# A change to a kernel

A Trainium2 kernel in Tile. Each change is traced through the code before it is run; then its result is given, and at the end why.

## The inputs

From the reference program:

~~~python
D_MODEL = 1024
BATCH = 1
SEQ = 512
DEPTH = 1
N_META = 16
A_HEADS = 4
A_DK = 64
A_DV = 2 * A_DK
B_HEADS = 4
B_DQ = 128
B_DC = 256
B_DV = 128
IDX_HEADS = 8
IDX_DIM = 64
IDX_TOPK_MAX = 256
REL_BUCKETS = 32
REL_MAX_DIST = 128
N_BIAS_HEADS = A_HEADS + B_HEADS
D_FF = 2816
Q_BLOCK = 128
EPS = 1e-6
A_SCALE = A_DK ** -0.5
B_SCALE = B_DC ** -0.5
IN_SIZES = (
    A_HEADS * 2 * A_DK,
    A_HEADS * 2 * A_DK,
    A_HEADS * A_DV,
    B_HEADS * B_DQ,
    B_DC,
    IDX_HEADS * IDX_DIM,
    IDX_DIM,
    IDX_HEADS,
)
N_IN = sum(IN_SIZES)
IN_SPLITS = [int(v) for v in np.cumsum(IN_SIZES)[:-1]]
D_MIX = A_HEADS * A_DV + B_HEADS * B_DV
kernel_name = 'hymba_diffattn_dsa_macaron'
_drawn_inputs = setup_inputs
def setup_inputs(seed: int = 0) -> dict:
    key = jax.random.key(seed)
    ks = jax.random.split(key, 32)
    f32 = jnp.float32
    def nrm(k, shape, scale):
        return jax.random.normal(k, shape, f32) * scale
    def gain(k, shape):
        return 1.0 + 0.02 * jax.random.normal(k, shape, f32)
    L = DEPTH
    return {
        'x': nrm(ks[0], (BATCH, SEQ, D_MODEL), 1.0),
        'meta_tokens': nrm(ks[1], (N_META, D_MODEL), 1.0),
        'rel_bias': nrm(ks[2], (REL_BUCKETS, N_BIAS_HEADS), 0.1),
        'ffn1_norm': gain(ks[3], (L, D_MODEL)),
        'ffn1_w_gate': nrm(ks[4], (L, D_MODEL, D_FF), D_MODEL ** -0.5),
        'ffn1_w_up': nrm(ks[5], (L, D_MODEL, D_FF), D_MODEL ** -0.5),
        'ffn1_w_down': nrm(ks[6], (L, D_FF, D_MODEL), D_FF ** -0.5),
        'mix_norm': gain(ks[7], (L, D_MODEL)),
        'w_in': nrm(ks[8], (L, D_MODEL, N_IN), D_MODEL ** -0.5),
        'a_q_norm': gain(ks[9], (L, A_DK)),
        'a_k_norm': gain(ks[10], (L, A_DK)),
        'a_lambda_q1': nrm(ks[11], (L, A_DK), 0.1),
        'a_lambda_k1': nrm(ks[12], (L, A_DK), 0.1),
        'a_lambda_q2': nrm(ks[13], (L, A_DK), 0.1),
        'a_lambda_k2': nrm(ks[14], (L, A_DK), 0.1),
        'a_subln': gain(ks[15], (L, A_DV)),
        'b_kv_norm': gain(ks[16], (L, B_DC)),
        'b_w_uk': nrm(ks[17], (L, B_HEADS, B_DQ, B_DC), B_DQ ** -0.5),
        'b_q_norm': gain(ks[18], (L, B_DC)),
        'b_w_uv': nrm(ks[19], (L, B_HEADS, B_DC, B_DV), B_DC ** -0.5),
        'w_out': nrm(ks[20], (L, D_MIX, D_MODEL), D_MIX ** -0.5),
        'ffn2_norm': gain(ks[21], (L, D_MODEL)),
        'ffn2_w_gate': nrm(ks[22], (L, D_MODEL, D_FF), D_MODEL ** -0.5),
        'ffn2_w_up': nrm(ks[23], (L, D_MODEL, D_FF), D_MODEL ** -0.5),
        'ffn2_w_down': nrm(ks[24], (L, D_FF, D_MODEL), D_FF ** -0.5),
    }
def setup_inputs(seed=0):
    import zlib
    import numpy as np
    out = dict(_drawn_inputs(seed))
    spreads = {}
    factors = {'ffn1_norm': 4.708,
     'mix_norm': 2.72,
     'a_q_norm': 5.233,
     'a_k_norm': 5.195,
     'a_lambda_k2': 3.114,
     'a_subln': 36.935,
     'b_kv_norm': 8.0,
     'b_q_norm': 8.0,
     'ffn2_norm': 22.063,
     'rel_bias': 5.934,
     'a_lambda_k1': 2.895}
    for name, (base, spread) in spreads.items():
        noise = np.random.default_rng([zlib.crc32(name.encode()), seed]).standard_normal(out[name].shape)
        drawn = base * np.exp(spread * noise) if base else spread * noise
        out[name] = __import__('jax').numpy.asarray(drawn.astype(out[name].dtype))
    for name, factor in factors.items():
        out[name] = (out[name] * factor).astype(out[name].dtype)
    return out
~~~

## The kernel

This version passes the check below. Parts that the changes do not touch are left out, as marked.

~~~python
import math
from contextlib import ExitStack, nullcontext
import numpy as np
import concourse.bass as bass
import concourse.tile as tile
from concourse import mybir
from concourse.act_sets import SETS
from concourse.masks import make_identity
from concourse._compat import with_exitstack
F32 = mybir.dt.float32
F32R = mybir.dt.float32r
AF = mybir.ActivationFunctionType
OP = mybir.AluOpType
AX = mybir.AxisListType
P = 128
D = 1024
KC = D // P
DFF = 2816
NF = DFF // P
SEQ = 512
META = 16
T = SEQ + META
NQ = SEQ // P
A_H = 4
DK = 64
B_H = 4
DC = 256
I_H = 8
I_D = 64
TOPK = min(256, SEQ // 4)
EPS = 1e-6
BIG = 1e30
BUCKETS = 32
MAX_DIST = 128
ETAB = T + P
LOG_EXP = [i for i, x in enumerate(SETS) if x.name == "natural_log_exp_and_others"][0]
LAM_INIT = 0.8 - 0.6 * math.exp(-0.3 * 0)
WSLOT = 4 * 264
PRM = {}
MARK = lambda label: None
O_QA, O_KA, O_VA, O_QB, O_CKV, O_IQ, O_IK, O_IW = 0, 512, 1024, 1536, 2048, 2304, 2816, 2880
G_F1, G_MIX, G_F2, G_SUB, G_BQ, G_AQ, G_AK, G_N = 0, 8, 16, 24, 25, 27, 28, 29
def f32(ap):
    return ap.bitcast(F32)
def kts(t):
    return META + P * (t + 1)
class Weights:
    def __init__(self, nc, pool, blocks):
        self.nc, self.pool, self.blocks = nc, pool, blocks
        self.raw, self.parts = {}, {}
        self.low = nc.vector
        self.limit = len(blocks)
        self.nload = self.nconv = self.nget = 0
    def load(self, parts=1):
        i = self.nload
        if i >= min(len(self.blocks), self.limit):
            return
        self.nload += 1
        b = self.blocks[i]
        t = self.pool.tile([P, WSLOT], F32, tag="raw", bufs=3, name=f"wr{i}")
        w = b.shape[1] // parts
        for x in range(parts):
            self.nc.sync.dma_start(t[:, x * w: (x + 1) * w], b[:, x * w: (x + 1) * w])
        self.raw[i] = t
    def conv(self, low=None, parts=1):
        i = self.nconv
        if i >= len(self.blocks):
            return
        while self.nload <= i:
            self.load()
        self.nconv += 1
        n = self.blocks[i].shape[1]
        r = self.raw.pop(i)
        hi = self.pool.tile([P, WSLOT], F32R, tag="whi", bufs=2, name=f"wh{i}")
        lo = self.pool.tile([P, WSLOT], F32R, tag="wlo", bufs=2, name=f"wl{i}")
        w = n // parts
        for x in range(parts):
            c = slice(x * w, (x + 1) * w)
            self.nc.scalar.activation(hi[:, c], r[:, c], AF.Copy)
            (low or self.low).tensor_sub(lo[:, c], r[:, c], f32(hi[:, c]))
        self.parts[i] = (hi, lo)
        self.load()
    def get(self, ahead=True):
        i = self.nget
        self.nget += 1
        while self.nconv <= i:
            self.conv()
        if ahead:
            while self.nconv <= i + 1 and self.nconv < len(self.blocks):
                self.conv()
        return self.parts.pop(i)
@with_exitstack
def layer(ctx: ExitStack, tc: tile.TileContext, xT, gcols, kvg, lamv, rel, onehot,
          w1g, w1u, w1d, w2g, w2u, w2d, win_t, win_n, win_c, uk, uv, wo, out):
    nc = tc.nc
    def at(name):
        o = PRM.get(name, 0)
        return tc.high_priority(offset=o) if o else nullcontext()
    def prm(name, d):
        return PRM.get(name, d)
    PE, V, A, G = nc.tensor, nc.vector, nc.scalar, nc.gpsimd
    pool = ctx.enter_context(tc.tile_pool(name="sb", bufs=1))
    wpool = ctx.enter_context(tc.tile_pool(name="wts", bufs=1))
    small = ctx.enter_context(tc.tile_pool(name="small", bufs=4))
    psum = ExitStack()
    def psum_pool(name):
        psum.close()
        return psum.enter_context(tc.tile_pool(name=name, bufs=1, space=bass.MemoryType.PSUM, reuse_waits="tile"))
    cur = [psum_pool("ps1")]
    dram = ctx.enter_context(tc.tile_pool(name="dram", bufs=1, space=bass.MemoryType.DRAM))
    def pa(name):
        return cur[0].tile([P, 2, 512], F32, tag="pa", bufs=3, name=name)
    def pb(name):
        return cur[0].tile([P, 512], F32, tag="pb", bufs=2, name=name)
    h0 = pool.tile([P, KC, T], F32, tag="h", name="h0")
    res = [h0]
    hg = pool.tile([P, 2 * KC * T], F32R, name="hg")
    hgh = hg[:, : KC * T].rearrange("p (c t) -> p c t", c=KC)
    hgl = hg[:, KC * T:].rearrange("p (c t) -> p c t", c=KC)
    AR = pool.tile([P, 2 * NF * T + 32], F32R, name="AR")
    FA = pool.tile([P, 6624], F32, name="FA")
    R = pool.tile([P, T], F32, name="R")
    sqr = pool.tile([P, 2, T], F32R, name="sqr")
    Rn = pool.tile([P, 5], F32, name="Rn")
    score_off = [0, 144, 144 + 272, 144 + 272 + 400]
    scores = [FA[:, score_off[t]: score_off[t] + kts(t)] for t in range(NQ)]
    sqs, vv = FA[:, 0:T], FA[:, T: 2 * T]
    TT = [FA[:, 1344 + i * T: 1344 + (i + 1) * T] for i in range(2)]
    tmp = [FA[:, 2400 + i * T: 2400 + (i + 1) * T] for i in range(6)]
    TB = [FA[:, 5568 + i * T: 5568 + (i + 1) * T] for i in range(2)]
# ... lines 131 to 148 left out
    ws = Weights(nc, wpool, blocks)
    gc = pool.tile([P, G_N], F32, name="gc")
    def log_exp_tables():
        ins = mybir.InstLoadActFuncSet(
            act_func_set_id=LOG_EXP, name=nc.get_next_instruction_name(),
            engine=mybir.EngineType.Activation, ins=[], outs=[])
        return tc.keep_in_program_order(A.add_instruction(ins))
# ... lines 156 to 164 left out
    ident = pool.tile([P, P], F32, name="ident")
    make_identity(nc, ident)
    onesr = pool.tile([P, P], F32R, name="onesr")
    epst = pool.tile([P, 1], F32, name="epst")
# ... lines 169 to 172 left out
    def rsqrt_start(o, ss, n):
        A.activation(o, ss, AF.Ln, scale=1.0 / n, bias=epst)
        A.activation(o, o, AF.Exp, scale=-0.5)
    def rsqrt_refine(o, ss, n, w):
        V.scalar_tensor_tensor(w, ss, n * EPS, o, op0=OP.add, op1=OP.mult)
        V.scalar_tensor_tensor(w, w, -0.5 / n, o, op0=OP.mult, op1=OP.mult)
        V.scalar_tensor_tensor(o, w, 1.5, o, op0=OP.add, op1=OP.mult)
    def rsqrt_small(ss, n):
        shp = [P, ss.shape[1]]
        y = small.tile(shp, F32, tag=f"ry{shp[1]}", bufs=2, name="ry")
        w = small.tile(shp, F32, tag=f"rw{shp[1]}", bufs=2, name="rw")
        rsqrt_start(y, ss, n)
        rsqrt_refine(y, ss, n, w)
        return y
    def halves(ap, n):
        return ap.rearrange("p (a b) -> p a b", a=2) if n > 512 else ap
    def split_h(m, goff, c0):
        g, h = gc[:, goff + m: goff + m + 1], res[0]
        A.activation(hgh[:, m, c0:], h[:, m, c0:], AF.Copy, scale=g)
        V.scalar_tensor_tensor(hgl[:, m, c0:], h[:, m, c0:], g, f32(hgh[:, m, c0:]),
                               op0=OP.mult, op1=OP.subtract)
    def square_h(m, c0, add):
        h = res[0]
        if m == 0:
            A.activation(sqs[:, c0:], h[:, m, c0:], AF.Square)
        else:
            t = TT[m % 2]
            A.activation(t[:, c0:], h[:, m, c0:], AF.Square)
            add.tensor_add(sqs[:, c0:], sqs[:, c0:], t[:, c0:])
    def rms_total(goff, c0):
        A.activation(sqr[:, 0, c0:], sqs[:, c0:], AF.Copy)
        V.tensor_sub(sqr[:, 1, c0:], sqs[:, c0:], f32(sqr[:, 0, c0:]))
        parts = [(0, T // 2), (T // 2, T)] if T - c0 > 512 else [(c0, T)]
        for a, b in parts:
            ps = pb("rms")[:, : b - a]
            for k in range(2):
                PE.matmul(ps, onesr, sqr[:, k, a:b], start=(k == 0), stop=(k == 1))
            rsqrt_start(R[:, a:b], ps, D)
            rsqrt_refine(R[:, a:b], ps, D, TT[0][:, a:b])
    kvgt = pool.tile([P, DC], F32, name="kvgt")
    lam = pool.tile([P, 1], F32, name="lam")
    gk = pool.tile([P, 1], F32, name="gk")
    gb = pool.tile([P, 2], F32, name="gb")
    gs = pool.tile([P, 1], F32, name="gs")
    dtab = dram.tile([I_H + 1, ETAB], F32, name="dtab")
    drep = dram.tile([I_H + 1, P, ETAB], F32, name="drep")
    oh = FA[:, 5568: 5568 + ETAB]
    rb = small.tile([BUCKETS + 1, I_H + 1], F32, tag="rb", bufs=1, name="rb")
# ... lines 221 to 225 left out
    G.dma_start(kvgt, bass.AP(tensor=kvg.tensor, offset=kvg.offset, ap=[[0, P], [1, DC]]))
    G.dma_start(lt, bass.AP(tensor=lamv.tensor, offset=lamv.offset, ap=[[0, P], [DK, 4], [1, DK]]))
    def mixer_constants():
        lsum = small.tile([P, 2], F32, tag="lsum", bufs=1, name="lsum")
        V.tensor_mul(lt[:, 0:2, :], lt[:, 0:2, :], lt[:, 2:4, :])
        V.reduce_sum(lsum, lt[:, 0:2, :], axis=AX.X)
        lexp = small.tile([P, 2], F32, tag="lexp", bufs=1, name="lexp")
        A.activation(lexp, lsum, AF.Exp)
        V.tensor_scalar(lam, lexp[:, 0:1], lexp[:, 1:2], LAM_INIT, op0=OP.subtract, op1=OP.add)
        V.tensor_scalar(gk, gc[:, G_AQ: G_AQ + 1], gc[:, G_AK: G_AK + 1], -(DK ** -0.5),
                        op0=OP.mult, op1=OP.mult)
        V.tensor_scalar_mul(gb, gc[:, G_BQ: G_BQ + 2], -(DC ** -0.5))
        V.tensor_scalar_mul(gs, gc[:, G_SUB: G_SUB + 1], 1.0 - LAM_INIT)
    def bias_table():
        ptab = pa("ptab")
        for i in range(2):
            PE.matmul(ptab[: I_H + 1, i, : ETAB // 2], rb,
                      oh[: BUCKETS + 1, i * (ETAB // 2): (i + 1) * (ETAB // 2)], start=True, stop=True)
        tabs = FA[:, 1344: 1344 + ETAB]
        A.activation(tabs[: I_H + 1, :].rearrange("p (a b) -> p a b", a=2), ptab[: I_H + 1, :, : ETAB // 2],
                     AF.Copy, scale=-1.0)
        G.dma_start(dtab, tabs[: I_H + 1, :])
        G.dma_start(drep, bass.AP(tensor=dtab.tensor, offset=dtab.offset,
                                  ap=[[ETAB, I_H + 1], [0, P], [1, ETAB]]))
    def load_bias(dst, hd):
        G.dma_start(dst, bass.AP(tensor=drep.tensor, offset=drep.offset + hd * P * ETAB + P - 1,
                                 ap=[[ETAB - 1, P], [1, T]]))
    def bias_win(tt, t):
        return tt[:, P * (NQ - 1 - t): T]
    ws.conv(parts=2)
# ... lines 256 to 267 left out
        def pv(ps):
            return ps[:, :, : T // 2] if n > 512 else ps[:, 0, :n]
        def mm(ps, wh, wl, nk, xh, xl, k0, ktot):
            wh = wh[:, : nk * P].rearrange("p (k m) -> p k m", k=nk)
            wl = wl[:, : nk * P].rearrange("p (k m) -> p k m", k=nk)
            for k in range(nk):
                kk = k0 + k
                for p_, (w, x) in enumerate(((wh, xh), (wh, xl), (wl, xh))):
                    for i, (a, b) in enumerate(cols):
                        PE.matmul(ps[:, i, : b - a], w[:, k, :], x[:, kk, a:b],
                                  start=(kk == 0 and p_ == 0), stop=(kk == ktot - 1 and p_ == 2))
# ... lines 279 to 305 left out
    hsave = dram.tile([P, KC, SEQ], F32, name="hsave")
    def post1(m):
        split_h(m, G_MIX, 0)
        square_h(m, 0, G)
        nc.sync.dma_start(hsave[:, m, :], h0[:, m, META:])
    MARK("ffn1")
    def after1():
        rms_total(G_F1, 0)
        with_tables.close()
# ... lines 315 to 318 left out
    SL = 4096
    slot = [AR[:, SL + i * 2080: SL + (i + 1) * 2080] for i in range(4)]
    kh, kl = [s[:, 0:T] for s in slot], [s[:, T: 2 * T] for s in slot]
    qh, ql = [s[:, 1056: 1568] for s in slot], [s[:, 1568: 2080] for s in slot]
    ikh, ikl = slot[3][:, 0:T], slot[3][:, T: 2 * T]
    qlh = [s[:, 0:1024].rearrange("p (c t) -> p c t", c=2) for s in slot]
    qll = [s[:, 1024:2048].rearrange("p (c t) -> p c t", c=2) for s in slot]
    VA = SL + 4 * 2080
    vah = AR[:, VA: VA + 2560].rearrange("p (j d) -> p j d", j=5)
    val = AR[:, VA + 2560: VA + 5120].rearrange("p (j d) -> p j d", j=5)
    CN = VA + 5120
    cnh = AR[:, CN: CN + 1280].rearrange("p (j d) -> p j d", j=5)
    cnl = AR[:, CN + 1280: CN + 2560].rearrange("p (j d) -> p j d", j=5)
    cth = AR[:, CN + 2560: CN + 3616].rearrange("p (c t) -> p c t", c=2)
    ctl = AR[:, CN + 3616: CN + 4672].rearrange("p (c t) -> p c t", c=2)
# ... lines 334 to 337 left out
    def tok(j):
        return (0, P) if j == 0 else (META + P * (j - 1), META + P * j)
    pe_q = []
    def fill(k):
        for _ in range(k):
            if pe_q:
                pe_q.pop(0)()
    def proj_t(ps, full, nfill=0):
        wh, wl = ws.get()
        wh = wh[:, :1024].rearrange("p (k m) -> p k m", k=KC)
        wl = wl[:, :1024].rearrange("p (k m) -> p k m", k=KC)
        cols = [(0, T // 2), (T // 2, T)] if full else [(META, T)]
        for k in range(KC):
            for p_, (w, x) in enumerate(((wh, hgh), (wh, hgl), (wl, hgh))):
                for i, (a, b) in enumerate(cols):
                    o = ps[:, i, : b - a] if full else ps[:, : b - a]
                    PE.matmul(o, w[:, k, :], x[:, k, a:b], start=(k == 0 and p_ == 0),
                              stop=(k == KC - 1 and p_ == 2))
            if nfill and k % nfill == nfill - 1:
                fill(1)
    def split_ps(hi, lo, src):
        A.activation(hi, src, AF.Copy)
        V.tensor_sub(lo, src, f32(hi))
    MARK("iq/ik")
    ws.low = G
    ws.limit = n_before_wo
# ... lines 364 to 366 left out
    wq = pool.tile([P, NQ, I_H], F32, name="wq")
    cau = TT[1]
    load_bias(cau, I_H)
    def natural(tiles, n, evac, nfill, mid=None):
        wn = [None, None]
        pts = {}
        for s in range(2):
# ... lines 374 to 378 left out
            for x, j in enumerate(tiles):
                if s == 0 and x % 2 == 0:
                    pts[x // 2] = pa("nat")
                ps = pts[x // 2][:, x % 2, :n]
                a, b = tok(j)
                for k in range(4):
                    kk = s * 4 + k
                    for p_, (w, xx) in enumerate(((wh, hgh), (wh, hgl), (wl, hgh))):
                        PE.matmul(ps, xx[:, kk, a:b], w[:, k, :], start=(kk == 0 and p_ == 0),
                                  stop=(kk == KC - 1 and p_ == 2))
                with at("nevac"):
                    if s == 1:
                        evac(x, j, ps)
                fill(nfill)
    def dots_unit(t, hd):
        c, b = hd // 2, 64 * (hd % 2)
        K = kts(t)
        parts = [(0, K)] if K <= 512 else [(0, K // 2), (K // 2, K)]
        for (u0, u1) in parts:
            ps = pb(f"dt{t}_{hd}")[:, : u1 - u0]
            with at("dotpe"):
                for p_, (l, r) in enumerate(((iqh, ikh), (iqh, ikl), (iql, ikh))):
                    PE.matmul(ps, l[c][b: b + 64, t * P: (t + 1) * P], r[b: b + 64, u0:u1],
                              start=(p_ == 0), stop=(p_ == 2))
            rl = tmp[hd % 2][:, u0:u1]
            with at("dota"):
                A.activation(rl, ps, AF.Relu, scale=I_D ** -0.5)
            sc = scores[t][:, u0:u1]
            with at("dotv"):
                if hd == 0:
                    V.scalar_tensor_tensor(sc, rl, wq[:, t, hd: hd + 1], bias_win(cau, t)[:, u0:u1],
                                           op0=OP.mult, op1=OP.add if t == 0 else OP.subtract)
                else:
                    V.scalar_tensor_tensor(sc, rl, wq[:, t, hd: hd + 1], sc, op0=OP.mult, op1=OP.add)
        if hd == I_H - 1:
            with tc.high_priority(offset=prm('topk', -1000)):
                if t == 0:
                    drop_lowest()
# ... lines 417 to 420 left out
    rlim = pool.tile([P, META], F32, name="rlim")
    G.memset(rlim, 3.3e38)
    G.affine_select(out=rlim, in_=rlim, pattern=[[-1, META]], compare_op=OP.is_ge, fill=-3.2e38,
                    base=META - TOPK, channel_multiplier=1)
    def drop_lowest():
        neg = small.tile([P, kts(0)], F32, tag="neg", bufs=1, name="neg")
        V.tensor_scalar_mul(neg, scores[0][:, ::-1], -1.0)
        for r in range(0, META, 8):
            m8 = small.tile([P, 8], F32, tag="m8", name="m8")
            V.max(m8, neg)
            V.tensor_tensor(m8, m8, rlim[:, r: r + 8], op=OP.min)
            V.match_replace(neg, m8, neg, -3e38)
        V.tensor_scalar(scores[0], neg[:, ::-1], -2e38, BIG, op0=OP.is_lt, op1=OP.mult)
    def topk_round(t):
        m8 = small.tile([P, 8], F32, tag="m8", name="m8")
        V.max(m8, scores[t])
        V.match_replace(scores[t], m8, scores[t], -3e38)
    def topk_mask(t):
        V.tensor_scalar(scores[t], scores[t], -2e38, BIG, op0=OP.is_gt, op1=OP.mult)
    css = small.tile([P, 5], F32, tag="css", bufs=1, name="css")
    craw = FA[:, 2400 + 2 * T: 2400 + 2 * T + 5 * DC].rearrange("p (j d) -> p j d", j=5)
    def ckv_evac(x, j, ps):
        rn = Rn[:, j: j + 1]
        if j > 0:
            V.tensor_scalar(wq[:, j - 1, :], ps[:, DC: DC + I_H], rn, rn, op0=OP.mult, op1=OP.mult)
            V.tensor_scalar_mul(wq[:, j - 1, :], wq[:, j - 1, :], I_H ** -0.5)
        A.activation(craw[:, j, :], ps[:, :DC], AF.Copy, scale=rn)
        sq = tmp[5][:, 0:DC]
        A.activation(sq, craw[:, j, :], AF.Square, accum_out=css[:, j: j + 1])
    def row_scales():
        rms_total(G_MIX, 0)
        pr = pb("rn")
        for j in range(5):
            a, b = tok(j)
            PE.transpose(pr[:, j * 32: (j + 1) * 32], R[:32, a:b], ident[:32, :32])
        V.tensor_copy(Rn, pr[:, : 160].rearrange("p (j c) -> p j c", j=5)[:, :, 0])
    def queue_dots(ts, hds):
        for t in ts:
            for hd in hds:
                pe_q.append(lambda t=t, hd=hd: dots_unit(t, hd))
    def ckv_norm():
        rc = rsqrt_small(css, DC)
        for j in range(5):
            V.scalar_tensor_tensor(craw[:, j, :], craw[:, j, :], rc[:, j: j + 1], kvgt,
                                   op0=OP.mult, op1=OP.mult)
        A.activation(cnh, craw, AF.Copy)
        V.tensor_sub(cnl, craw, f32(cnh))
    MARK("ckv")
    natural([1, 2, 3, 4, 0], DC + I_H, ckv_evac, 0, row_scales)
    load_bias(TT[0], 0)
    ps = pa("ik")
# ... lines 472 to 474 left out
    split_ps(ikh, ikl, tmp[0])
    dts = prm("dt", (3, 2, 1, 0))
    early = prm("early", 2)
    for c in range(4):
        ps = pa(f"iq{c}")[:, 0, :]
        proj_t(ps, False, prm("iqf", 1) if c > 1 else 0)
        split_ps(iqh[c], iql[c], ps)
        if c == 1:
            queue_dots(dts[:early], range(4))
    queue_dots(dts[:early], range(4, 8))
    queue_dots(dts[early:], range(8))
    if prm("ckvn", 0):
        ckv_norm()
    def ckv_finish():
        for c in range(2):
            transposes(lambda j, nr: craw[:nr, j, c * P: (c + 1) * P], cth[:, c, :], ctl[:, c, :], None)
    def transposes(src, dh, dl, gain, tiles=(0, 1, 2, 3, 4)):
        groups = [[0, 1, 2], [3, 4]] if 0 in tiles else [[1, 2, 3, 4]]
        pos = 0
        for g in groups:
            with at("hfpe"):
                pt = tr_bank()
                n = 0
                for j in g:
                    w = META if j == 0 else P
                    PE.transpose(pt[:, n: n + w], src(j, w), ident[:w, :w])
                    n += w
            if gain is None:
                split_ps(dh[:, pos: pos + n], dl[:, pos: pos + n], pt[:, :n])
            else:
                A.activation(dh[:, pos: pos + n], pt[:, :n], AF.Copy, scale=gain)
                V.scalar_tensor_tensor(dl[:, pos: pos + n], pt[:, :n], gain, f32(dh[:, pos: pos + n]),
                                       op0=OP.mult, op1=OP.subtract)
            pos += n
    tr_bank = lambda: pb("tr")
    kraw = craw
    kss = small.tile([P, 20], F32, tag="kss", bufs=1, name="kss")
    ncall = [0]
    def head_evac(x, j, ps):
        rn = Rn[:, j: j + 1]
        A.activation(kraw[:, x, :], ps, AF.Copy, scale=rn)
        sq = tmp[5][:, 0:DC]
        if ncall[0] in prm("cact", ()):
            for g in range(4):
                d = slice(g * DK, (g + 1) * DK)
                A.activation(sq[:, d], ps[:, d], AF.Square, scale=rn, accum_out=kss[:, 4 * x + g: 4 * x + g + 1])
        else:
            A.activation(sq, ps, AF.Square, scale=rn)
            V.reduce_sum(kss[:, 4 * x: 4 * x + 4], sq.rearrange("p (g d) -> p g d", g=4), axis=AX.X)
        ncall[0] += 1
    def heads_norm(nt):
        with at("hnorm"):
            rk = rsqrt_small(kss[:, : 4 * nt], DK)
            kv_ = kraw[:, :nt, :].rearrange("p j (g d) -> p (j g) d", g=4)
            V.tensor_mul(kv_, kv_, rk[:, :, None].to_broadcast([P, 4 * nt, DK]))
    def heads_finish(g, nt, dh, dl, gain):
        off = 0 if nt == 5 else 1
        for i in range(2):
            hd = 2 * g + i
            transposes(lambda j, nr: kraw[:nr, j - off, i * P: (i + 1) * P], dh[hd], dl[hd], gain,
                       (0, 1, 2, 3, 4) if nt == 5 else (1, 2, 3, 4))
    def va_evac(g):
        def f(x, j, ps):
            rn = Rn[:, j: j + 1]
            o = vah[:, j, g * DC: (g + 1) * DC]
            A.activation(o, ps, AF.Copy, scale=rn)
            V.scalar_tensor_tensor(val[:, j, g * DC: (g + 1) * DC], ps, rn, f32(o),
                                   op0=OP.mult, op1=OP.subtract)
        return f
    all5, q4 = [0, 1, 2, 3, 4], [1, 2, 3, 4]
    nf = prm("nf", (1, 1, 1))
    MARK("ka")
    if not prm("ckvn", 0):
        ckv_norm()
    natural(all5, DC, head_evac, nf[0], ckv_finish)
    heads_norm(5)
    MARK("qa")
    natural(q4, DC, head_evac, nf[1], lambda: heads_finish(0, 5, kh, kl, gk))
    heads_norm(4)
    MARK("va")
    natural(all5, DC, va_evac(0), nf[2], lambda: heads_finish(0, 4, qh, ql, None))
    while pe_q:
        fill(1)
    MARK("att")
    h2 = pool.tile([P, KC * T], F32R, tag="h", name="h2")
    aTh, aTl = [[x[:, i * 2048: (i + 1) * 2048].rearrange("p (c t) -> p c t", c=4) for x in (h2, hg)]
                for i in range(2)]
    MB = CN + 4672
    aMh = [AR[:META, MB: MB + 512], hg[:META, 4096:4608]]
    aMl = [AR[:META, MB + 512: MB + 1024], hg[:META, 4608:5120]]
    olh, oll = (hg[:, 5120 + i * 1024: 6144 + i * 1024].rearrange("p (c t) -> p c t", c=2) for i in range(2))
    pp2 = psum_pool("ps2")
    def bank(tag, bufs):
        return pp2.tile([P, 512], F32, tag=tag, bufs=bufs, name=f"p_{tag}")
    tr_bank = lambda: bank("ch", 2)
    uku, uvu, buf = [], [], {}
    units = []
    for kind, hd in prm('order', ((0, 0), (0, 1), (0, 2), (1, 0), (0, 3), (1, 1), (1, 2), (1, 3))):
        units += [(kind, hd, t) for t in range(NQ)]
    n = len(units)
    st = {}
    wab = [None, None]
    def nat_tile(x, j, evac, mid=None):
        if x == 0:
            for s_ in range(2):
                wab[s_] = [w[:, : 4 * DC].rearrange("p (k m) -> p k m", k=4) for w in ws.get(ahead=False)]
        ps = bank("ch", 2)[:, :DC]
        a, b = tok(j)
        with at("fpe"):
            for kk in range(KC):
                wh, wl = wab[kk // 4]
                for p_, (w, xx) in enumerate(((wh, hgh), (wh, hgl), (wl, hgh))):
                    PE.matmul(ps, xx[:, kk, a:b], w[:, kk % 4, :], start=(kk == 0 and p_ == 0),
                              stop=(kk == KC - 1 and p_ == 2))
        if mid is not None:
            mid()
        with at("fev"):
            evac(x, j, ps)
        if j == 4 and prm("pre", 1):
            with at("fconv"):
                ws.conv()
                if ws.nconv < n_before_wo - 6:
                    ws.conv()
    def q_b(c):
        ps = bank("ch", 2)
        with at("qb"):
            proj_t(ps, False)
        with at("qbe"):
            split_ps(qbh[c], qbl[c], ps)
    fillers = []
    for x, j in enumerate(all5):
        fillers.append(lambda x=x, j=j: nat_tile(x, j, head_evac))
    fillers.append(lambda: heads_norm(5))
    for x, j in enumerate(q4):
        fillers.append(lambda x=x, j=j: nat_tile(x, j, head_evac, (lambda: heads_finish(1, 5, kh, kl, gk)) if x == 0 else None))
    fillers.append(lambda: heads_norm(4))
    for x, j in enumerate(all5):
        fillers.append(lambda x=x, j=j: nat_tile(x, j, va_evac(1), (lambda: heads_finish(1, 4, qh, ql, None)) if x == 0 else None))
    for c in range(4):
        fillers.append(lambda c=c: q_b(c))
    bsel = [0, 0, 0, 1, 0, 1, 0, 1]
    need = {}
    nfill_done = [0]
    def fill_to(k):
        while nfill_done[0] < k and fillers:
            nfill_done[0] += 1
            fillers.pop(0)()
    def bias_of(i):
        return bias_win(TT[(i // 4) % 2], units[i][2])
    def u_mask(i):
        kind, hd, t = units[i]
        if kind == 1:
            with at("mask"):
                G.tensor_add(TB[i % 2][:, : kts(t)], bias_of(i), scores[t])
    def u_scores(i):
        kind, hd, t = units[i]
        K = kts(t)
        if t == 2 and i + 2 < n:
            load_bias(TT[(i // 4 + 1) % 2], units[i + 2][1] + A_H * units[i + 2][0])
        big = K > 512
        parts = [(0, K // 2), (K // 2, K)] if big else [(0, K)]
        views = []
        for m in range(2 if kind == 0 else 1):
            for x, (a, b) in enumerate(parts):
                ps = bank("s", 4)
                o = ps[:, : b - a]
                views.append((m, a, b, o))
                with at("scores"):
                    if kind == 0:
                        r0 = 64 * m
                        for p_, (l, r) in enumerate(((qh, kh), (qh, kl), (ql, kh))):
                            PE.matmul(o, l[hd][r0: r0 + 64, t * P: (t + 1) * P], r[hd][r0: r0 + 64, a:b],
                                      start=(p_ == 0), stop=(p_ == 2))
                    else:
                        for c in range(2):
                            for p_, (l, r) in enumerate(((qlh, cth), (qlh, ctl), (qll, cth))):
                                PE.matmul(o, l[hd][:, c, t * P: (t + 1) * P], r[:, c, a:b],
                                          start=(c == 0 and p_ == 0), stop=(c == 1 and p_ == 2))
        st[i] = views
    def u_soft(i):
        kind, hd, t = units[i]
        K = kts(t)
        bt = bias_of(i) if kind == 0 else TB[i % 2][:, :K]
        pair = (tmp[0:2], TB)[i % 2] if i < 4 else tmp[(i % 3) * 2: (i % 3) * 2 + 2]
        sm = [(pair[m][:, :K], small.tile([P, 2], F32, tag=f"mn{m}", name="mn"))
              for m in range(2 if kind == 0 else 1)]
        for m, a, b, o in st[i]:
            s, mn = sm[m]
            with at("softv"):
                V.tensor_tensor_reduce(out=s[:, a:b], in0=o, in1=bt[:, a:b], scale=1.0,
                                       scalar=3e38 if a == 0 else mn[:, 0:1], op0=OP.add, op1=OP.min,
                                       accum_out=mn[:, 0:1] if a == 0 else mn[:, 1:2])
        sm = [(s, mn[:, 1:2] if K > 512 else mn[:, 0:1]) for s, mn in sm]
        sums = small.tile([P, 2], F32, tag="sums", name="sums")
        for m, (s, mn) in enumerate(sm):
            with at("softa"):
                A.activation(s, s, AF.Exp, scale=-1.0, bias=mn, accum_out=sums[:, m: m + 1])
        st[i] = (sm, sums)
    def u_norm(i):
        kind = units[i][0]
        sm, sums = st[i]
        nm = len(sm)
        rs = small.tile([P, 2], F32, tag="rs", name="rs")
        s0 = sm[0][0]
        with at("norm"):
            V.reciprocal(rs[:, :nm], sums[:, :nm])
        with at("norm"):
            if kind == 0:
                s1 = sm[1][0]
                if i in prm("gact", ()):
                    V.tensor_mul(rs[:, 1:2], rs[:, 1:2], lam)
                    A.activation(s1, s1, AF.Copy, scale=rs[:, 1:2])
                else:
                    V.tensor_scalar(s1, s1, rs[:, 1:2], lam, op0=OP.mult, op1=OP.mult)
                V.scalar_tensor_tensor(s0, s0, rs[:, 0:1], s1, op0=OP.mult, op1=OP.subtract)
            elif i in prm("hact", ()):
                A.activation(s0, s0, AF.Copy, scale=rs[:, 0:1])
            else:
                V.tensor_scalar_mul(s0, s0, rs[:, 0:1])
    def u_trans(i):
        t, b = units[i][2], bsel[i // 4]
        s0 = st[i][0][0][0]
        pt = bank("tr", 2)
        with at("trans"):
            for c in range(t + 1):
                PE.transpose(pt[:, c * P: (c + 1) * P], s0[:, META + c * P: META + (c + 1) * P], ident)
            pm = pt[:META, (t + 1) * P: (t + 2) * P] if t < NQ - 1 else bank("tr", 2)[:META, :P]
            PE.transpose(pm, s0[:, :META], ident)
        pc = pt[:, : (t + 1) * P].rearrange("p (c q) -> p c q", c=t + 1)
        st[i] = (pc, pm)
    def u_high(i):
        t, b = units[i][2], bsel[i // 4]
        pc, pm = st[i]
        q = slice(t * P, (t + 1) * P)
        with at("high"):
            A.activation(aTh[b][:, : t + 1, q], pc, AF.Copy)
            A.activation(aMh[b][:, q], pm, AF.Copy)
    def u_low(i):
        t, b = units[i][2], bsel[i // 4]
        pc, pm = st.pop(i)
        q = slice(t * P, (t + 1) * P)
        with at("low"):
            V.tensor_sub(aTl[b][:, : t + 1, q], pc, f32(aTh[b][:, : t + 1, q]))
            V.tensor_sub(aMl[b][:, q], pm, f32(aMh[b][:, q]))
    def values(o, vh, vl, d0, b):
        seq = []
        for v, a in ((vh, aMh[b]), (vh, aMl[b]), (vl, aMh[b])):
            seq.append((o, v[:META, 0, d0: d0 + P], a))
        for c in range(NQ):
            for v, a in ((vh, aTh[b]), (vh, aTl[b]), (vl, aTh[b])):
                seq.append((o[:, c * P:], v[:, c + 1, d0: d0 + P], a[:, c, c * P:]))
        with at("val"):
            for x, (oo, l, r) in enumerate(seq):
                PE.matmul(oo, l, r, start=(x == 0), stop=(x == len(seq) - 1))
    def head_a(hd, b):
        o = bank("ch", 2)
        vv_ = buf["vv"] if hd > 0 else FA[:, 5568:]
        sq, ov, y = vv_[:, :SEQ], vv_[:, SEQ: 2 * SEQ], R[:, :SEQ]
        values(o, vah, val, hd * P, b)
        yield
        if hd in prm("fold", ()):
            with at("ca1"):
                A.activation(ov, o, AF.Copy)
                G.tensor_mul(sq, ov, ov)
                A.activation(sqr[:, 0, :SEQ], sq, AF.Copy)
                G.tensor_sub(sqr[:, 1, :SEQ], sq, f32(sqr[:, 0, :SEQ]))
            yield
            ms = bank("ch", 2)
            for k in range(2):
                PE.matmul(ms, onesr, sqr[:, k, :SEQ], start=(k == 0), stop=(k == 1))
            yield
            with at("ca2"):
                rsqrt_start(y, ms, P)
            yield
            yield
            with at("ca3"):
                rsqrt_refine(y, ms, P, sq)
                V.scalar_tensor_tensor(y, ov, gs, y, op0=OP.mult, op1=OP.mult)
        else:
            with at("ca1"):
                A.activation(sq, o, AF.Square)
                A.activation(ov, o, AF.Copy)
            yield
            ms = bank("ch", 2)
            with at("ca2p"):
                for t in range(NQ):
                    PE.matmul(ms[:, t: t + 1], sq[:, t * P: (t + 1) * P], f32(onesr[:, 0:1]), start=True, stop=True)
            yield
            ya = small.tile([P, NQ], F32, tag="ray", bufs=2, name="ray")
            wa = small.tile([P, NQ], F32, tag="raw", bufs=2, name="raw")
            with at("ca2"):
                rsqrt_start(ya, ms[:, :NQ], P)
            yield
            with at("ca3"):
                rsqrt_refine(ya, ms[:, :NQ], P, wa)
            yield
            yt = bank("ch", 2)
            with at("ca3p"):
                PE.transpose(yt[:NQ, :P], ya, ident)
            ys = small.tile([NQ, P], F32, tag="ys", bufs=2, name="ys")
            with at("ca3a"):
                A.activation(ys, yt[:NQ, :P], AF.Copy)
            yield
            yb = bank("ch", 2)
            with at("ca3b"):
                for t in range(NQ):
                    PE.matmul(yb[:, t * P: (t + 1) * P], ident[:NQ, t: t + 1].to_broadcast([NQ, P]), ys,
                              start=True, stop=True)
            yield
            with at("ca3v"):
                V.scalar_tensor_tensor(y, ov, gs, yb, op0=OP.mult, op1=OP.mult)
        yield
        yield
        while hd not in qdone:
            yield
        with at("ca4"):
            A.activation(oh_[hd], y, AF.Copy)
        yield
        yield
        with at("ca5"):
            V.tensor_sub(ol_[hd], y, f32(oh_[hd]))
        yield
    def head_b(hd, b):
        for c in range(2):
            ol = bank("ch", 2)
            values(ol, cnh, cnl, c * P, b)
            yield
            with at("cb1"):
                A.activation(olh[:, c, :], ol, AF.Copy)
                V.tensor_sub(oll[:, c, :], ol, f32(olh[:, c, :]))
            yield
        o = bank("ch", 2)
        uvh, uvl = uvu
        for c in range(2):
            for p_, (l, r) in enumerate(((uvh, olh), (uvh, oll), (uvl, olh))):
                PE.matmul(o, l[:, hd, c, :], r[:, c, :], start=(c == 0 and p_ == 0),
                          stop=(c == 1 and p_ == 2))
        yield
        with at("cb2"):
            A.activation(oh_[4 + hd], o, AF.Copy)
            V.tensor_sub(ol_[4 + hd], o, f32(oh_[4 + hd]))
        yield
    def q_latent(hd):
        ukh, ukl = uku
        qlraw = buf["ql"][:, :1024].rearrange("p (t c) -> p t c", t=NQ)
        ss = small.tile([P, NQ], F32, tag="qss", name="qss")
        src = []
        e = hd in prm("eact", ())
        for t in range(NQ):
            if t % 2 == 0:
                pq = bank("ch", 2).rearrange("p (b c) -> p b c", b=2)
            with at("qpe"):
                for p_, (l, r) in enumerate(((qbh, ukh), (qbh, ukl), (qbl, ukh))):
                    PE.matmul(pq[:, t % 2, :], l[hd][:, t * P: (t + 1) * P], r[:, hd, :],
                              start=(p_ == 0), stop=(p_ == 2))
            if e:
                src.append(pq[:, t % 2, :])
            else:
                with at("qa1"):
                    A.activation(qlraw[:, t, :], pq[:, t % 2, :], AF.Copy, scale=Rn[:, t + 1: t + 2])
        qdone.add(hd)
        yield
        y = small.tile([P, NQ], F32, tag="rqy", bufs=2, name="rqy")
        w = small.tile([P, NQ], F32, tag="rqw", bufs=2, name="rqw")
        with at("qa2"):
            for t in range(NQ):
                if e:
                    A.activation(buf["sq"][:, :DC], src[t], AF.Square, scale=Rn[:, t + 1: t + 2],
                                 accum_out=ss[:, t: t + 1])
                else:
                    A.activation(buf["sq"][:, :DC], qlraw[:, t, :], AF.Square, accum_out=ss[:, t: t + 1])
            rsqrt_start(y, ss, DC)
        yield
        with at("qv"):
            rsqrt_refine(y, ss, DC, w)
            if e:
                V.tensor_mul(y, y, Rn[:, 1:])
                for t in range(NQ):
                    A.activation(qlraw[:, t, :], src[t], AF.Copy, scale=y[:, t: t + 1])
            else:
                for t in range(NQ):
                    V.tensor_scalar_mul(qlraw[:, t, :], qlraw[:, t, :], y[:, t: t + 1])
        yield
        for c in range(2):
            pt = bank("ch", 2)
            with at("qt"):
                for t in range(NQ):
                    PE.transpose(pt[:, t * P: (t + 1) * P], qlraw[:, t, c * P: (c + 1) * P], ident)
            g = gb[:, c: c + 1]
            with at("qe"):
                A.activation(qlh[hd][:, c, :], pt, AF.Copy, scale=g)
                V.scalar_tensor_tensor(qll[hd][:, c, :], pt, g, f32(qlh[hd][:, c, :]),
                                       op0=OP.mult, op1=OP.subtract)
            if c == 0:
                yield
        qready.add(hd)
    chains, qchains = [], []
    qdone, qready = set(), set()
    def advance(gs_, k=99):
        for g in list(gs_)[:k]:
            if next(g, 1) == 1:
                gs_.remove(g)
    L1, L2, L3, LS = (prm(k, d) for k, d in (("L1", 1), ("L2", 2), ("L3", 2), ("LS", 1)))
    for j in range(LS):
        u_mask(j)
        u_scores(j)
    def score_step(i):
        kind, hd, t = units[i]
        while kind == 1 and hd not in qready:
            advance(qchains, 1)
        u_scores(i)
    steps = dict(
        n=lambda i: u_norm(i - L1) if 0 <= i - L1 < n else None,
        c=lambda i: advance(chains),
        t=lambda i: u_trans(i - L2) if 0 <= i - L2 < n else None,
        s=lambda i: u_soft(i) if i < n else None,
        q=lambda i: advance(qchains, 1),
        h=lambda i: u_high(i - L2) if 0 <= i - L2 < n else None,
        l=lambda i: u_low(i - L3) if 0 <= i - L3 < n else None,
        m=lambda i: u_mask(i + LS) if i + LS < n else None,
        S=lambda i: score_step(i + LS) if i + LS < n else None,
    )
    QS = prm("QS", 7)
    i = 0
    while i < n or chains or qchains or st:
        for k in prm("loop", "nctsqhclmS"):
            steps[k](i)
        if 0 <= i - L3 < n and units[i - L3][2] == NQ - 1:
            kind, hd, t = units[i - L3]
            chains.append((head_a, head_b)[kind](hd, bsel[(i - L3) // 4]))
            next(chains[-1])
        if i == QS:
            fill_to(99)
            for x, w in ((uku, ws.get(ahead=False)), (uvu, ws.get(ahead=False))):
                x += list(w)
            uku[:] = [w[:, :1024].rearrange("p (h c) -> p h c", h=B_H) for w in uku]
            uvu[:] = [w[:, :1024].rearrange("p (h c d) -> p h c d", h=B_H, c=2) for w in uvu]
            for x in ("ql", "vv", "sq"):
                buf[x] = wpool.tile([P, WSLOT], F32, tag="raw", bufs=3, name=f"buf_{x}")
        for hd in range(A_H):
            if i == max(QS + prm("qd", 2) * hd, units.index((0, hd, NQ - 1))):
                qchains.append(q_latent(hd))
        fill_to(max(12 if i >= 3 else 0, prm("fill", tuple(range(3, 40, 3)))[i] if i < 12 else 99))
        if i == n - 1:
            ws.limit = len(blocks)
            ws.conv(V)
        i += 1
    h3 = pool.tile([P, KC, T], F32, tag="h", name="h3")
    res[0] = h3
    for m in range(KC):
        nc.sync.dma_start(h3[:, m, META:], hsave[:, m, :])
    cur[0] = psum_pool("ps3")
    MARK("wo")
    for m in range(KC):
        ps = pb(f"wo{m}")
        wh, wl = ws.get()
        wh = wh[:, :1024].rearrange("p (k m) -> p k m", k=KC)
        wl = wl[:, :1024].rearrange("p (k m) -> p k m", k=KC)
        for k in range(KC):
            for p_, (w, x) in enumerate(((wh, oh_), (wh, ol_), (wl, oh_))):
                PE.matmul(ps, w[:, k, :], x[k], start=(k == 0 and p_ == 0), stop=(k == KC - 1 and p_ == 2))
        V.tensor_add(h3[:, m, META:], ps, h3[:, m, META:])
        split_h(m, G_F2, META)
        square_h(m, META, G)
    with_tables.close()
    def store(m):
        nc.sync.dma_start(out[m], h3[:, m, META:])
    MARK("ffn2")
    ws.low = V
    ffn(None, META, lambda: rms_total(G_F2, META), store)
    psum.close()
def _bucket_onehot():
    e = np.arange(ETAB)
    n = np.maximum(T - 1 - e, 0)
    exact = BUCKETS // 2
    nf = np.maximum(n, 1).astype(np.float32)
    large = exact + (np.log(nf / np.float32(exact)) / np.float32(math.log(MAX_DIST / exact))
                     * np.float32(BUCKETS - exact)).astype(np.int32)
    b = np.where(n < exact, n, np.minimum(large, BUCKETS - 1))
    b = np.where(e > T - 1, BUCKETS, b)
    return (np.arange(BUCKETS + 1)[:, None] == b[None, :]).astype(np.float32)
def _lhs_blocks(w):
    k, n = w.shape
    return np.ascontiguousarray(w.reshape(k // P, P, n // P, P).transpose(2, 1, 0, 3).reshape(n // P, P, k))
def _rhs_halves(w):
    n = w.shape[1]
    return w.reshape(2, 4, P, n).transpose(0, 2, 1, 3).reshape(2, P, 4 * n)
def arrays_of(inputs):
# ... lines 963 to 966 left out
    cols = [a["ffn1_norm"][0].reshape(KC, P).T, a["mix_norm"][0].reshape(KC, P).T,
            a["ffn2_norm"][0].reshape(KC, P).T, a["a_subln"][0][:, None],
            a["b_q_norm"][0].reshape(2, P).T, np.tile(a["a_q_norm"][0], 2)[:, None],
            np.tile(a["a_k_norm"][0], 2)[:, None]]
# ... lines 971 to 982 left out
    f["win_t"] = np.concatenate([_lhs_blocks(np.concatenate([ik, ik], axis=1)), _lhs_blocks(iq),
                                 _lhs_blocks(w[:, O_QB: O_CKV])], axis=0)
    groups = [w[:, o + i * DC: o + (i + 1) * DC] for i, o in ((0, O_KA), (0, O_QA), (0, O_VA), (1, O_KA), (1, O_QA), (1, O_VA))]
    f["win_n"] = np.ascontiguousarray(np.stack([_rhs_halves(g) for g in groups]))
    f["win_c"] = np.ascontiguousarray(_rhs_halves(np.concatenate([w[:, O_CKV: O_IQ], w[:, O_IW:]], axis=1)))
    f["uk"] = np.ascontiguousarray(a["b_w_uk"][0].transpose(1, 0, 2).reshape(P, B_H * DC))
    f["uv"] = np.ascontiguousarray(a["b_w_uv"][0].reshape(B_H, 2, P, P).transpose(2, 0, 1, 3).reshape(P, 1024))
    f["wo"] = _lhs_blocks(a["w_out"][0])
    return f
_INS = ["xT", "gcols", "kvg", "lamv", "rel", "onehot", "w1g", "w1u", "w1d", "w2g", "w2u", "w2d",
        "win_t", "win_n", "win_c", "uk", "uv", "wo"]
def kernel(**inputs):
# ... lines 995 to 998 left out
    args = [nc.dram_tensor(n, arrays[n].shape, mybir.dt.from_np(arrays[n].dtype), kind="ExternalInput").ap()
            for n in _INS]
    out = nc.dram_tensor("out_0_dram", (KC, P, SEQ), F32, kind="ExternalOutput").ap()
# ... lines 1002 to 1004 left out
    o = r.results[0]["out_0_dram"]
    return np.ascontiguousarray(o.reshape(D, SEQ).T)[None]
~~~

## The check

Each version is built for the chip and then run in the instruction-level simulator with its race detector on. The run must end, and the outputs must be finite and agree with the reference within bounds. A version can fail by a data race, a semaphore race, a deadlock, NaN or inf, wrong values, a read of memory that it has not written, or a refusal by the build. The simulator fills memory that was never written with NaN and refuses most reads of bytes that still belong to an earlier tile. Tile gives a tile its slot at its first write; tiles of one tag take their slots in the order in which the code first writes them, while other ready work may be reordered; a deadlock over slots is found when the kernel is built.

## Change 1, to the kernel above

~~~diff
--- before.py
+++ after.py
@@ -564,9 +564,11 @@
     aMl = [AR[:META, MB + 512: MB + 1024], hg[:META, 4608:5120]]
     olh, oll = (hg[:, 5120 + i * 1024: 6144 + i * 1024].rearrange("p (c t) -> p c t", c=2) for i in range(2))
     pp2 = psum_pool("ps2")
-    def bank(tag, bufs):
+    nbank = dict(zip(("s", "tr", "ch", "fl"), prm("banks", (4, 2, 2, 0))))
+    def bank(tag):
+        bufs = nbank[tag]
         return pp2.tile([P, 512], F32, tag=tag, bufs=bufs, name=f"p_{tag}")
-    tr_bank = lambda: bank("ch", 2)
+    tr_bank = lambda: bank(prm("trb", "ch"))
     uku, uvu, buf = [], [], {}
     units = []
     for kind, hd in prm('order', ((0, 0), (0, 1), (0, 2), (1, 0), (0, 3), (1, 1), (1, 2), (1, 3))):
@@ -578,7 +580,7 @@
         if x == 0:
             for s_ in range(2):
                 wab[s_] = [w[:, : 4 * DC].rearrange("p (k m) -> p k m", k=4) for w in ws.get(ahead=False)]
-        ps = bank("ch", 2)[:, :DC]
+        ps = bank("fl" if nbank["fl"] else "ch")[:, :DC]
         a, b = tok(j)
         with at("fpe"):
             for kk in range(KC):
@@ -592,11 +594,12 @@
             evac(x, j, ps)
         if j == 4 and prm("pre", 1):
             with at("fconv"):
-                ws.conv()
+                lows = [V if x else G for x in prm("flow", (0, 0))]
+                ws.conv(lows[0])
                 if ws.nconv < n_before_wo - 6:
-                    ws.conv()
+                    ws.conv(lows[1])
     def q_b(c):
-        ps = bank("ch", 2)
+        ps = bank("fl" if nbank["fl"] else "ch")
         with at("qb"):
             proj_t(ps, False)
         with at("qbe"):
@@ -633,23 +636,21 @@
             load_bias(TT[(i // 4 + 1) % 2], units[i + 2][1] + A_H * units[i + 2][0])
         big = K > 512
         parts = [(0, K // 2), (K // 2, K)] if big else [(0, K)]
-        views = []
-        for m in range(2 if kind == 0 else 1):
-            for x, (a, b) in enumerate(parts):
-                ps = bank("s", 4)
-                o = ps[:, : b - a]
-                views.append((m, a, b, o))
-                with at("scores"):
-                    if kind == 0:
-                        r0 = 64 * m
-                        for p_, (l, r) in enumerate(((qh, kh), (qh, kl), (ql, kh))):
-                            PE.matmul(o, l[hd][r0: r0 + 64, t * P: (t + 1) * P], r[hd][r0: r0 + 64, a:b],
+        views = [(m, a, b, bank("s")[:, : b - a]) for (a, b) in parts for m in range(2 if kind == 0 else 1)]
+        with at("scores"):
+            if kind == 0:
+                for x in range(len(parts)):
+                    for p_, (l, r) in enumerate(((qh, kh), (qh, kl), (ql, kh))):
+                        for m, a, b, o in views[2 * x: 2 * x + 2]:
+                            w = slice(64 * m, 64 * m + 64)
+                            PE.matmul(o, l[hd][w, t * P: (t + 1) * P], r[hd][w, a:b],
                                       start=(p_ == 0), stop=(p_ == 2))
-                    else:
-                        for c in range(2):
-                            for p_, (l, r) in enumerate(((qlh, cth), (qlh, ctl), (qll, cth))):
-                                PE.matmul(o, l[hd][:, c, t * P: (t + 1) * P], r[:, c, a:b],
-                                          start=(c == 0 and p_ == 0), stop=(c == 1 and p_ == 2))
+            else:
+                for m, a, b, o in views:
+                    for c in range(2):
+                        for p_, (l, r) in enumerate(((qlh, cth), (qlh, ctl), (qll, cth))):
+                            PE.matmul(o, l[hd][:, c, t * P: (t + 1) * P], r[:, c, a:b],
+                                      start=(c == 0 and p_ == 0), stop=(c == 1 and p_ == 2))
         st[i] = views
     def u_soft(i):
         kind, hd, t = units[i]
@@ -694,11 +695,11 @@
     def u_trans(i):
         t, b = units[i][2], bsel[i // 4]
         s0 = st[i][0][0][0]
-        pt = bank("tr", 2)
+        pt = bank("tr")
         with at("trans"):
             for c in range(t + 1):
                 PE.transpose(pt[:, c * P: (c + 1) * P], s0[:, META + c * P: META + (c + 1) * P], ident)
-            pm = pt[:META, (t + 1) * P: (t + 2) * P] if t < NQ - 1 else bank("tr", 2)[:META, :P]
+            pm = pt[:META, (t + 1) * P: (t + 2) * P] if t < NQ - 1 else bank(prm("pmb", "tr"))[:META, :P]
             PE.transpose(pm, s0[:, :META], ident)
         pc = pt[:, : (t + 1) * P].rearrange("p (c q) -> p c q", c=t + 1)
         st[i] = (pc, pm)
@@ -727,7 +728,7 @@
             for x, (oo, l, r) in enumerate(seq):
                 PE.matmul(oo, l, r, start=(x == 0), stop=(x == len(seq) - 1))
     def head_a(hd, b):
-        o = bank("ch", 2)
+        o = bank("ch")
         vv_ = buf["vv"] if hd > 0 else FA[:, 5568:]
         sq, ov, y = vv_[:, :SEQ], vv_[:, SEQ: 2 * SEQ], R[:, :SEQ]
         values(o, vah, val, hd * P, b)
@@ -739,7 +740,7 @@
                 A.activation(sqr[:, 0, :SEQ], sq, AF.Copy)
                 G.tensor_sub(sqr[:, 1, :SEQ], sq, f32(sqr[:, 0, :SEQ]))
             yield
-            ms = bank("ch", 2)
+            ms = bank("ch")
             for k in range(2):
                 PE.matmul(ms, onesr, sqr[:, k, :SEQ], start=(k == 0), stop=(k == 1))
             yield
@@ -755,7 +756,7 @@
                 A.activation(sq, o, AF.Square)
                 A.activation(ov, o, AF.Copy)
             yield
-            ms = bank("ch", 2)
+            ms = bank("ch")
             with at("ca2p"):
                 for t in range(NQ):
                     PE.matmul(ms[:, t: t + 1], sq[:, t * P: (t + 1) * P], f32(onesr[:, 0:1]), start=True, stop=True)
@@ -768,14 +769,14 @@
             with at("ca3"):
                 rsqrt_refine(ya, ms[:, :NQ], P, wa)
             yield
-            yt = bank("ch", 2)
+            yt = bank("ch")
             with at("ca3p"):
                 PE.transpose(yt[:NQ, :P], ya, ident)
             ys = small.tile([NQ, P], F32, tag="ys", bufs=2, name="ys")
             with at("ca3a"):
                 A.activation(ys, yt[:NQ, :P], AF.Copy)
             yield
-            yb = bank("ch", 2)
+            yb = bank("ch")
             with at("ca3b"):
                 for t in range(NQ):
                     PE.matmul(yb[:, t * P: (t + 1) * P], ident[:NQ, t: t + 1].to_broadcast([NQ, P]), ys,
@@ -796,14 +797,14 @@
         yield
     def head_b(hd, b):
         for c in range(2):
-            ol = bank("ch", 2)
+            ol = bank("ch")
             values(ol, cnh, cnl, c * P, b)
             yield
             with at("cb1"):
                 A.activation(olh[:, c, :], ol, AF.Copy)
                 V.tensor_sub(oll[:, c, :], ol, f32(olh[:, c, :]))
             yield
-        o = bank("ch", 2)
+        o = bank("ch")
         uvh, uvl = uvu
         for c in range(2):
             for p_, (l, r) in enumerate(((uvh, olh), (uvh, oll), (uvl, olh))):
@@ -822,7 +823,7 @@
         e = hd in prm("eact", ())
         for t in range(NQ):
             if t % 2 == 0:
-                pq = bank("ch", 2).rearrange("p (b c) -> p b c", b=2)
+                pq = bank("ch").rearrange("p (b c) -> p b c", b=2)
             with at("qpe"):
                 for p_, (l, r) in enumerate(((qbh, ukh), (qbh, ukl), (qbl, ukh))):
                     PE.matmul(pq[:, t % 2, :], l[hd][:, t * P: (t + 1) * P], r[:, hd, :],
@@ -856,7 +857,7 @@
                     V.tensor_scalar_mul(qlraw[:, t, :], qlraw[:, t, :], y[:, t: t + 1])
         yield
         for c in range(2):
-            pt = bank("ch", 2)
+            pt = bank("ch")
             with at("qt"):
                 for t in range(NQ):
                     PE.transpose(pt[:, t * P: (t + 1) * P], qlraw[:, t, c * P: (c + 1) * P], ident)
~~~

### Trace

1. Hunks in order.
- `bank(tag)` takes `bufs` from `nbank`; `PRM = {}` gives s=4, tr=2, ch=2, fl=0. `tr_bank` defaults to "ch".
- `nat_tile` and `q_b`: tag "fl" if `nbank["fl"]`, else "ch".
- `nat_tile` conversion: `ws.conv(lows[0])` and `ws.conv(lows[1])`, with `lows` from `prm("flow", (0, 0))`.
- `u_scores`: `views` is built first, ordered by part and then by m. For kind 0 the matmuls of m=0 and m=1 alternate. Kind 1 is re-indented.
- `u_trans`: `pt` on "tr", `pm` on `prm("pmb", "tr")`.
- `head_a`, `head_b`, `q_latent`: `bank("ch", 2)` becomes `bank("ch")`.

2. Is the PSUM budget altered? `zip(("s", "tr", "ch", "fl"), (4, 2, 2, 0))` gives 4+2+2 = 8 tiles of [128, 512] fp32, 2 KiB each, so 8 banks. `nbank["fl"]` is 0, which is false, so both conditional calls give "ch" and no tile is made with `bufs=0`. Does a two-argument call survive? The old file has them in `tr_bank`, `nat_tile`, `q_b`, `u_scores`, `u_trans` (two), `head_a` (five), `head_b` (two) and `q_latent` (two). Each appears in a hunk. The left-out ranges lie before `def bank` or in the host code.

3. Does `lows` change an engine? Both entries are `G`. The old call used `(low or self.low)`, with `ws.low = G` set before this phase and `ws.low = V` set only at ffn2. The engine is GpSimd either way, and `lo`, `r`, `hi` are SBUF tiles of `wpool`, so no PSUM operand reaches it. The comprehension variable `x` is local to the comprehension; the argument `x` of `nat_tile` keeps its value and is not used afterwards.

4. Kind 0 indices by hand. `kts(t)` = 144, 272, 400, 528.
- t=0: parts [(0,144)], views [(0,0,144,A), (1,0,144,B)]. x=0 takes `views[0:2]`. Issue order: A p0, B p0, A p1, B p1, A p2, B p2.
- t=2: the same with 400 columns.
- t=3: parts [(0,264), (264,528)], views [(0,0,264,A), (1,0,264,B), (0,264,528,C), (1,264,528,D)]. x=0 takes A, B; x=1 takes `views[2:4]` = C, D.
`w = slice(64 * m, 64 * m + 64)` equals the old `r0: r0 + 64`. Stationary operand `l[hd][w, ...]` is [64,128], moving `r[hd][w, a:b]` is [64, at most 400], within `kh`'s 528 columns. Every view gets `start` at p0 and `stop` at p2, with the three products in the old order, so each sum is formed as before.

5. Do the interleaved accumulation groups spoil each other? This is the new access pattern. The Trainium skill, "PSUM — Partial Sum Buffer", states that a first matmul clears the written bits of the whole bank that holds its output, on the quadrants it writes, and of no other bank, and that two open groups in one bank and quadrant cannot both start that way. The sequence A p0 (start), B p0 (start), A p1 would overwrite A's partial sum if A and B shared a bank. The comprehension calls `bank("s")` once per element, so A and B are two tiles, each a full 2 KiB bank, both live until `u_soft` reads them. B's start clears B's bank only; A p1 finds its bits set and adds.

6. Do the two row tiles collide? m=0 reads partitions 0–63 and m=1 reads 64–127, so neighbouring matmuls on TensorE now sit in different row groups and can run at once. The same page warns that two writes from different row tiles of one tiling mode into one bank and quadrant at the same time raise a collision. Neighbours within x=0 write A and B alternately. At the step from x=0 to x=1 the neighbours are B p2 (rows 64–127) and C p0 (rows 0–63), again different banks, because all four tiles are unread until `u_soft`. Each bank is written by one row tile throughout: A, C by rows 0–63, B, D by rows 64–127. When a slot passes to the other row tile in a later unit, the VectorE read in `u_soft` and the tile's release lie between the two writes.

7. Slots of tag "s", four of them. Loop order is "nctsqhclmS": trip i writes `u_soft(i)` before `score_step(i + 1)`.
- Prologue: unit 0 takes 2 slots.
- Trip 0: `u_soft(0)` reads both; unit 1 takes 2.
- Trip 2: `u_soft(2)` reads unit 2's pair; unit 3 takes 4, two free and two released by `u_soft(2)`.
- Trip 3: `u_soft(3)` reads A, B, C, D; unit 4 follows.
- Last unit 31 is kind 1, t=3: 2 slots.
First writes come in the order A, B, C, D, the order of allocation. Could A p1 now be held behind a B p0 that has no slot? B's slot, where it is not an unused one, is freed by `tensor_tensor_reduce` of an earlier unit, whose inputs are that unit's finished scores, its bias and its running minimum, none of which depends on the present unit's matmuls. The largest demand is 4 tiles against 4 slots, and no reader of them is needed to obtain the fourth. No cycle forms.

8. The consumer now sees another order for K=528. `for m, a, b, o in st[i]` runs:
- (0,0): `scalar=3e38`, writes `mn0[:, 0:1]`.
- (1,0): writes `mn1[:, 0:1]`.
- (0,264): reads `mn0[:, 0:1]`, writes `mn0[:, 1:2]`.
- (1,264): reads `mn1[:, 0:1]`, writes `mn1[:, 1:2]`.
Is a minimum read before it is written, or from the wrong map? `s, mn = sm[m]` selects per m, the tags are `mn0` and `mn1`, and for each m the a=0 part precedes the a=264 part. Is the running minimum held in the engine between the two parts? It travels through SBUF by `scalar=... mn[:, 0:1]`, so the interposed instruction for the other m does not disturb it. All 528 columns of both `s` buffers are written before `A.activation(s, s, AF.Exp, ...)`, which takes `mn[:, 1:2]`.

9. Kind 1. `range(1)` gives m=0 only: one view, or two for t=3, in part order. Each receives six matmuls, start at c=0, p0 and stop at c=1, p2, into its own tile. Only the `tile()` calls moved ahead, and slots are given at first write.

10. Priority. One `at("scores")` block replaces several; with `PRM` empty `at` returns `nullcontext()`. No block that carried a wait was removed.

11. Left-out lines: parts of `arrays_of`, `dots_unit`, `ffn`, `kernel` and `natural` are not printed; the diff does not touch them.

12. Weighing. The tag changes resolve to the old tags and counts, and the conversion stays on GpSimd. The riskiest new access is the alternation of two open groups from row tiles 0 and 64; it is closed by `bank("s")[:, : b - a]` inside the comprehension, which gives each (part, m) its own bank. Next is the reordered `mn` chain, closed by `s, mn = sm[m]`. A slot deadlock from altered scheduling is the remaining possibility, and step 7 finds no cycle. The version is expected to pass.

Verdict before the run: it passes the check (chance of passing: 91 in 100).

### Result

The version passed the check.

## Why change 1 passed

A near version failed with a data race:

~~~text
PsumBankConflict: PSUM bank conflict (core 0): PE WRITE(p_s_5283) and the earlier PE WRITE(p_s_5283) both use PSUM bank 0, partitions 0-31, and nothing orders them: the earlier instruction is PE instruction #3934 and engine PE is only synchronized with PE instructions through #3931. PSUM collision: two Tensor Engine matmuls from different row tiles (stationary operands at SBUF partitions 0 and 64, tiling mode 64x128) write the same PSUM bank quadrant (partitions 0-127 and 0-127) without ordering. The PE array runs different row tiles of one tiling mode concurrently; on trn2 this is NRT error 1004 (PSUM_COLLISION) at 4 or more fp32 columns per matmul and silently wrong sums at 1-2 columns.
[cut]
~~~

From that version to this one (the hunks that bear on the fault; one other is left out):

~~~diff
--- before.py
+++ after.py
@@ -636,29 +636,20 @@
             load_bias(TT[(i // 4 + 1) % 2], units[i + 2][1] + A_H * units[i + 2][0])
         big = K > 512
-        parts = [(META, K), (0, META)] if big else [(0, K)]
-        views, ps = [], None
-        for m in range(2 if kind == 0 else 1):
-            for x, (a, b) in enumerate(parts):
-                if x == 1:
-                    if m == 0:
-                        pm = bank("s")
-                    o = pm[:, m * META: (m + 1) * META]
-                elif m == 1 and 2 * K <= 512:
-                    o = ps[:, K: 2 * K]
-                else:
-                    ps = bank("s")
-                    o = ps[:, : b - a]
-                views.append((m, x, a, b, o))
-                with at("scores"):
-                    if kind == 0:
-                        r0 = 64 * m
-                        for p_, (l, r) in enumerate(((qh, kh), (qh, kl), (ql, kh))):
-                            PE.matmul(o, l[hd][r0: r0 + 64, t * P: (t + 1) * P], r[hd][r0: r0 + 64, a:b],
+        parts = [(0, K // 2), (K // 2, K)] if big else [(0, K)]
+        views = [(m, a, b, bank("s")[:, : b - a]) for (a, b) in parts for m in range(2 if kind == 0 else 1)]
+        with at("scores"):
+            if kind == 0:
+                for x in range(len(parts)):
+                    for p_, (l, r) in enumerate(((qh, kh), (qh, kl), (ql, kh))):
+                        for m, a, b, o in views[2 * x: 2 * x + 2]:
+                            w = slice(64 * m, 64 * m + 64)
+                            PE.matmul(o, l[hd][w, t * P: (t + 1) * P], r[hd][w, a:b],
                                       start=(p_ == 0), stop=(p_ == 2))
-                    else:
-                        for c in range(2):
-                            for p_, (l, r) in enumerate(((qlh, cth), (qlh, ctl), (qll, cth))):
-                                PE.matmul(o, l[hd][:, c, t * P: (t + 1) * P], r[:, c, a:b],
-                                          start=(c == 0 and p_ == 0), stop=(c == 1 and p_ == 2))
+            else:
+                for m, a, b, o in views:
+                    for c in range(2):
+                        for p_, (l, r) in enumerate(((qlh, cth), (qlh, ctl), (qll, cth))):
+                            PE.matmul(o, l[hd][:, c, t * P: (t + 1) * P], r[:, c, a:b],
+                                      start=(c == 0 and p_ == 0), stop=(c == 1 and p_ == 2))
         st[i] = views
     def u_soft(i):
~~~

The riskiest place is the kind-0 score matmuls. `w = slice(64 * m, 64 * m + 64)` puts m=0 on SBUF partitions 0–63 and m=1 on 64–127, two row tiles, and the change alternates them. The Trainium skill, "PSUM — Partial Sum Buffer", states the rule: two TensorE writes from different row tiles of one tiling mode into one bank and quadrant collide, and software must order them. The message states the same. The protecting code is `bank("s")[:, : b - a]` inside the `views` comprehension, which gives each (part, m) its own tile, at most 4 against 4 slots. It also keeps one map's `start` from clearing the other map's written-bits.

The near version shared banks. `elif m == 1 and 2 * K <= 512: o = ps[:, K: 2 * K]` holds only for t=0 (288; 544 exceeds 512), and `pm[:, m * META: (m + 1) * META]` shares a bank at t=3. The message names one tile, `p_s_5283`, for both writes, with stationary operands at partitions 0 and 64. Instruction #3934 is likely the last m=0 matmul, followed by the first m=1 matmul of unit 0 at t=0, the first unit scored. The message does not name the unit. No separate run of the `pm` conflict is shown. The simulator pass settles nothing about timing on the chip.

The trace in hindsight. The forecast was right. Step 6 decided it: "Each bank is written by one row tile throughout", resting on one `bank("s")` call per view. Step 5 closed the written-bits risk by the same line. Step 2 rests on left-out lines lying before `def bank` or in host code, which the printed markers confirm for the calls it counted. The result settles step 12's remaining doubt: no slot deadlock on tag "s" arose at build, with unit 3 taking all 4 slots. It also shows the reordered `mn` chain of step 8 gave correct values in the simulator.

To carry over. When score matmuls with stationary operands at partitions 0 and 64 are reordered or packed, check that each row tile writes its own PSUM tile; disjoint columns of one bank do not separate them.
